# A change to a kernel

A Trainium2 kernel in Tile. Each change is traced through the code before it is run; then its result is given, and at the end why.

## The inputs

From the reference program:

~~~python
D_MODEL = 1024
BATCH = 1
SEQ = 256
DEPTH = 1
D_MIX = D_MODEL
ATT_WIDTH = D_MIX // 2
RET_WIDTH = D_MIX - ATT_WIDTH
ATT_HEADS = 8
ATT_KV_HEADS = 2
ATT_HEAD_DIM = ATT_WIDTH // ATT_HEADS
IDX_HEADS = 4
IDX_DIM = 64
TOPK_MAX = 256
Q_BLOCK = 128
RET_HEADS = 4
RET_HEAD_DIM = RET_WIDTH // RET_HEADS
RET_CHUNK = 128
ROPE_BASE = 10000.0
N_BUCKETS = 32
MAX_DISTANCE = 128
N_EXPERTS = 32
TOP_K = 4
D_FF = D_MODEL
SWIGLU_ALPHA = 1.702
SWIGLU_LIMIT = 7.0
MOE_BLOCK = 256
LN_EPS = 1e-5
DN_ALPHA = (2 * DEPTH) ** 0.25
DN_BETA = (8 * DEPTH) ** -0.25
IN_SPLITS = (ATT_WIDTH, ATT_KV_HEADS * ATT_HEAD_DIM, ATT_KV_HEADS * ATT_HEAD_DIM,
             IDX_HEADS * IDX_DIM, IDX_DIM, IDX_HEADS,
             RET_WIDTH, RET_WIDTH, RET_WIDTH, RET_WIDTH)
D_IN = sum(IN_SPLITS)
kernel_name = "dsa_retention_hybrid_moe_deepnorm"
_drawn_inputs = setup_inputs
def setup_inputs(seed: int = 0) -> dict:
    key = jax.random.key(seed)
    ks = jax.random.split(key, 20)
    f32 = jnp.float32
    D = D_MODEL
    nrm = lambda k, s: jax.random.normal(k, s, f32)
    col_scale = np.ones((D_IN,), np.float32)
    offs = np.concatenate([[0], np.cumsum(IN_SPLITS)])
    for j in (2, 8):
        col_scale[offs[j]:offs[j + 1]] = DN_BETA
    w_in = nrm(ks[3], (DEPTH, D, D_IN)) * D ** -0.5 * jnp.asarray(col_scale)
    return {
        "x": nrm(ks[0], (BATCH, SEQ, D)),
        "c": nrm(ks[1], (BATCH, D)),
        "rel_bias": nrm(ks[2], (N_BUCKETS, ATT_HEADS)) * 0.5,
        "w_ada": nrm(ks[4], (DEPTH, D, 6 * D)) * D ** -0.5 * 0.2,
        "b_ada": nrm(ks[5], (DEPTH, 6 * D)) * 0.01,
        "w_in": w_in,
        "ret_norm_g": 1.0 + 0.05 * nrm(ks[6], (DEPTH, RET_WIDTH)),
        "w_out": nrm(ks[7], (DEPTH, D_MIX, D)) * D_MIX ** -0.5 * DN_BETA,
        "ln1_g": 1.0 + 0.05 * nrm(ks[8], (DEPTH, D)),
        "ln1_b": 0.01 * nrm(ks[9], (DEPTH, D)),
        "w_router": nrm(ks[10], (DEPTH, D, N_EXPERTS)) * D ** -0.5,
        "b_router": 0.01 * nrm(ks[11], (DEPTH, N_EXPERTS)),
        "w_gate_up": nrm(ks[12], (DEPTH, N_EXPERTS, D, 2 * D_FF)) * D ** -0.5 * DN_BETA,
        "b_gate_up": 0.01 * nrm(ks[13], (DEPTH, N_EXPERTS, 2 * D_FF)),
        "w_down": nrm(ks[14], (DEPTH, N_EXPERTS, D_FF, D)) * D_FF ** -0.5 * DN_BETA,
        "b_down": 0.01 * nrm(ks[15], (DEPTH, N_EXPERTS, D)),
        "ln2_g": 1.0 + 0.05 * nrm(ks[16], (DEPTH, D)),
        "ln2_b": 0.01 * nrm(ks[17], (DEPTH, D)),
    }
def setup_inputs(seed=0):
    import zlib
    import numpy as np
    out = dict(_drawn_inputs(seed))
    spreads = {}
    factors = {'b_ada': 4.021,
     'ret_norm_g': 4.169,
     'ln1_b': 4.172,
     'b_router': 7.644,
     'b_gate_up': 25.749,
     'b_down': 8.0,
     'ln2_b': 5.761,
     'rel_bias': 2.757}
    for name, (base, spread) in spreads.items():
        noise = np.random.default_rng([zlib.crc32(name.encode()), seed]).standard_normal(out[name].shape)
        drawn = base * np.exp(spread * noise) if base else spread * noise
        out[name] = __import__('jax').numpy.asarray(drawn.astype(out[name].dtype))
    for name, factor in factors.items():
        out[name] = (out[name] * factor).astype(out[name].dtype)
    return out
~~~

## The kernel

This version passes the check below.

~~~python
import math
from contextlib import ExitStack
import numpy as np
import concourse.bass as bass
import concourse.tile as tile
from concourse import mybir
F32 = mybir.dt.float32
F32R = mybir.dt.float32r
I32 = mybir.dt.int32
AF = mybir.ActivationFunctionType
OP = mybir.AluOpType
AX = mybir.AxisListType
SEQ, D, H = 256, 1024, 8
E, FF, CAP = 32, 1024, 64
LIMIT = CAP
NEG, PICKED, PAD = -1.0e30, -3.0e38, 3.0e38
ALPHA = 2.0 ** 0.25
EPS = 1e-5
RING = 6
DBG = None
MODS = 2
SPLIT = 192
def constants():
    f = np.float32
    i = np.arange(128)
    ident = np.eye(128, dtype=f)
    flip = ident[::-1].copy()
    below = (i[:, None] < i[None, :]).astype(f)
    acausal = np.where(i[None, :] > i[:, None], f(NEG), f(0))
    inv = (f(1.0) / (f(10000.0) ** (np.arange(0, 128, 2, dtype=f) / f(128)))).astype(f)
    ang = (np.arange(SEQ, dtype=f)[:, None] * inv[None, :]).astype(f).T
    cos = np.concatenate([np.cos(ang), np.cos(ang)]).astype(f)
    sin = np.concatenate([np.sin(ang), -np.sin(ang)]).astype(f)
    cst = np.concatenate([ident, flip, below, acausal, cos, sin], 1)
    u = 255 - np.arange(384)
    n = np.maximum(u, 0)
    nf = np.maximum(n, 1).astype(f)
    large = 16 + (np.log(nf / f(16)) / f(math.log(8.0)) * f(16)).astype(np.int32)
    bucket = np.where(n < 16, n, np.minimum(large, 31))
    hot = np.zeros((33, 384), f)
    hot[bucket, np.arange(384)] = 1
    hot[:, u < 0] = 0
    hot[32, u < 0] = 1
    lg = np.log(1.0 - 2.0 ** (-5.0 - np.arange(4)))
    dec = np.zeros((1, 4 * 384))
    for h in range(4):
        dec[0, h * 384:h * 384 + 256] = np.exp(lg[h] * np.arange(256)) * 128 ** -0.5
        dec[0, h * 384 + 256:(h + 1) * 384] = np.exp(-lg[h] * i)
    return {"cst": cst.astype(f), "hot": hot, "dec": dec.astype(f)}
def layer(ctx, tc, t, out):
    nc = tc.nc
    V, A, G, T = nc.vector, nc.scalar, nc.gpsimd, nc.tensor
    keep = ctx.enter_context(tc.tile_pool(name="keep", bufs=1))
    ring = ctx.enter_context(tc.tile_pool(name="ring", bufs=RING))
    psum = ctx.enter_context(tc.tile_pool(name="psum", bufs=2, space=bass.MemoryType.PSUM))
    dram = ctx.enter_context(tc.tile_pool(name="dram", bufs=1, space=bass.MemoryType.DRAM))
    pre = ExitStack()
    wk = pre.enter_context(tc.tile_pool(name="wk", bufs=1))
    def dbg(name, ap):
        if DBG is not None and name in DBG:
            nc.gpsimd.dma_start(out=DBG[name], in_=ap)
    def ps(tag, shape=(128, 512), name=None):
        return psum.tile(list(shape), F32, name=name or "ps_" + tag, tag=tag, bufs=4 if tag == "g" else 2)
    def mm(o, l, r, start=True, stop=True):
        T.matmul(o, l, r, start=start, stop=stop)
    def sb(name, *shape, pool=None, dt=F32, bufs=1, tag=None):
        return (pool or wk).tile(list(shape), dt, name=name, tag=tag or name, bufs=bufs)
    load = nc.sync.dma_start
    small = A.dma_start
    def spare(name, i, dt=F32):
        return ring.tile([128, 2048], dt, name=name, tag=f"x{i}", bufs=1)
    def rtile():
        return ring.tile([128, 2048], F32, name="w", tag="w", bufs=RING)
    scr7 = spare("scr7", 7).rearrange("p (i c) -> p i c", i=4)
    scr8, scr9, scr10 = spare("scr8", 8), spare("scr9", 9), spare("scr10", 10)
    scr6 = spare("scr6", 6)
    ident = sb("ident", 128, 128, pool=keep)
    small(out=ident, in_=t["cst"][:, 0:128])
    c8 = sb("c8", 8, 128)
    small(out=c8, in_=t["c"].rearrange("o (k p) -> (o k) p", p=128))
    rel = sb("rel", 33, H)
    V.memset(rel[32:33], NEG)
    small(out=rel[0:32], in_=t["rel_bias"])
    hot = scr7[0:33, 0, 0:384]
    small(out=hot, in_=t["hot"])
    ones = sb("ones", 128, 128, pool=keep)
    G.memset(ones, 1.0)
    slots = sb("slots", 128, CAP, pool=keep)
    G.iota(slots, pattern=[[1, CAP]], base=1, channel_multiplier=0, allow_small_or_imprecise_dtypes=True)
    if LIMIT < CAP:
        G.memset(slots[:, LIMIT:], -1.0)
    epsc = sb("epsc", 128, 1, pool=keep)
    G.memset(epsc, EPS)
    sg = sb("sg", 8, 128)
    A.activation(sg, c8, AF.Silu)
    pc = ps("t")
    T.transpose(pc[:, 0:8], sg, ident[0:8, 0:8])
    cT = sb("cT", 128, 8, 32)
    V.tensor_copy(cT, pc[:, 0:8, None].to_broadcast([128, 8, 32]))
    mods, b_ada = {}, {}
    def mod_bias(part):
        b_ada[part] = sb("b_ada", 128, 512)
        G.memset(b_ada[part], 0.0)
        small(out=b_ada[part][0:128:32], in_=t["b_ada"][0, part * 2048:(part + 1) * 2048].rearrange("(a b) -> a b", b=512))
    def mod_step(part, k):
        if k == 0:
            mods[part] = ps("s", name="pm")
        pm = mods[part]
        w = rtile()
        load(out=w, in_=t["w_ada"][0, k * 128:(k + 1) * 128, part * 2048:(part + 1) * 2048])
        for j in range(4):
            mm(pm[32 * j:32 * j + 32], cT[:, k], w[:, j * 512:(j + 1) * 512], k == 0, k == 7)
    def mod_row(part):
        row = sb("modrow", 128, 512, pool=keep)
        V.tensor_add(row, mods[part], b_ada[part])
        return row
    def mod_cols(row, lo, n):
        pt = ps("t", (128, 4, 128), name="pmt")
        for b in range(4):
            T.transpose(pt[:, b], row[:, b * 128:(b + 1) * 128], ident)
        col = sb(f"mc{lo}{n}", 128, n, 4, bufs=2)
        V.tensor_copy(col, pt.rearrange("p b (j q) -> p j b q", q=32)[:, lo:lo + n, :, 0])
        return col
    def bcast_row(dst, row, j, add):
        pb = ps("t", name="pb")
        mm(pb, ident[:, 32 * j:32 * j + 1].to_broadcast([128, 128]), row)
        V.tensor_scalar(dst, pb, add, None, op0=OP.add)
    mod_bias(0)
    pf = ps("t")
    mm(pf[0:8, 0:384], rel, hot)
    f8 = scr7[0:8, 1, 0:384]
    V.tensor_copy(f8, pf[0:8, 0:384])
    fd = dram.tile([8, 384], F32, name="fd")
    nc.gpsimd.dma_start(out=fd, in_=f8)
    hank = sb("hank", 128, H, 256, tag="k8a")
    fap = fd[:]
    nc.gpsimd.dma_start(out=hank, in_=bass.AP(tensor=fap.tensor, offset=fap.offset, ap=[[1, 128], [384, H], [1, 256]]))
    dec = scr9[0:1, 0:1536]
    small(out=dec, in_=t["dec"])
    decay = scr8[:, 0:1024].rearrange("p (h c) -> p h c", h=4)
    for h in range(4):
        pd = ps("t", name="pd")
        mm(pd[:, 0:256], dec[:, h * 384 + 256:(h + 1) * 384], dec[:, h * 384:h * 384 + 256])
        A.activation(decay[:, h], pd[:, 0:256], AF.Copy)
    G.affine_select(decay[:, :, 0:128], decay[:, :, 0:128], pattern=[[0, 4], [1, 128]], base=0,
                    channel_multiplier=-1, compare_op=OP.is_ge, fill=0.0)
    ret_g = scr7[0:1, 2]
    small(out=ret_g, in_=t["ret_norm_g"])
    retg = scr9[:, 1536:2048]
    pb = ps("t")
    mm(pb, ones[0:1, :], ret_g)
    A.activation(retg, pb, AF.Copy)
    ln8 = sb("ln8", 16, 128)
    small(out=ln8[0:8], in_=t["ln1_g"].rearrange("o (k p) -> (o k) p", p=128))
    small(out=ln8[8:16], in_=t["ln1_b"].rearrange("o (k p) -> (o k) p", p=128))
    lnc = sb("lnc", 128, 16)
    pb = ps("t")
    T.transpose(pb[:, 0:16], ln8, ident[0:16, 0:16])
    A.activation(lnc, pb[:, 0:16], AF.Copy)
    cst = sb("cst", 128, 896)
    small(out=cst, in_=t["cst"][:, 128:1024])
    flip, below, acausal = cst[:, 0:128], cst[:, 128:256], cst[:, 256:384]
    cos, sin = cst[:, 384:640], cst[:, 640:896]
    xn = []
    for k in range(8):
        mod_step(0, k)
        if k in (3, 4):
            xs = sb(f"x{k - 3}", 128, D)
            load(out=xs, in_=t["x"][0, (k - 3) * 128:(k - 2) * 128, :])
            xn.append(xs)
    xT = []
    for b in range(8):
        if b % 2 == 0:
            xT.append(ps("g", (128, 2, 256), name="xT"))
        for s in range(2):
            T.transpose(xT[b // 2][:, b % 2, s * 128:(s + 1) * 128], xn[s][:, b * 128:(b + 1) * 128], ident)
    bias = sb("bias", 128, H, 256, pool=keep, tag="nn")
    for h in range(0, H, 2):
        pb = ps("t", (128, 2, 256), name="pbias")
        mm(pb, flip, hank[:, h:h + 2])
        A.activation(bias[:, h:h + 2], pb, AF.Copy)
    row = mod_row(0)
    ca = mod_cols(row, 0, 4)
    sha = ca[:, 0:2].rearrange("p a b -> p (a b)")
    sc1 = sb("sc1", 128, 8)
    V.tensor_scalar(sc1, ca[:, 2:4].rearrange("p a b -> p (a b)"), 1.0, None, op0=OP.add)
    hh = spare("hh", 0, F32R).rearrange("p (k t) -> p k t", k=8)
    hl = spare("hl", 1, F32R).rearrange("p (k t) -> p k t", k=8)
    for b in range(8):
        src = xT[b // 2][:, b % 2]
        if b % 2 == 0:
            f2 = sb("hfull", 128, 2, 256, bufs=2, tag="zT")
        f = f2[:, b % 2]
        A.activation(f, src, AF.Identity, bias=sha[:, b:b + 1], scale=sc1[:, b:b + 1])
        V.tensor_copy(hh[:, b], f)
        V.tensor_sub(hl[:, b], f, hh[:, b].bitcast(F32))
    queue = [(p, k) for p in (1, 2) for k in range(8)]
    def mod_next(n=1):
        for p, k in queue[:n]:
            mod_step(p, k)
        del queue[:n]
    nsplit = [0]
    def split(w, views):
        i = nsplit[0]
        nsplit[0] += 1
        hi = spare("whi", 2 + 2 * (i % 2), F32R)
        lo = spare("wlo", 3 + 2 * (i % 2), F32R)
        for src, dst in views:
            A.activation(dst(hi), src, AF.Copy)
            (G if i % 4 == 3 and i < 13 else V).tensor_tensor(dst(lo), src, dst(hi).bitcast(F32), op=OP.subtract)
        return hi, lo
    def w_in(c0, n):
        w = rtile()
        wv = w[:, 0:8 * n].rearrange("p (k c) -> p k c", k=8)
        load(out=wv, in_=t["w_in"][0, :, c0:c0 + n].rearrange("(k p) c -> p k c", p=128))
        hi, lo = split(w, [(w[:, 0:8 * n], lambda d: d[:, 0:8 * n])])
        return [d[:, 0:8 * n].rearrange("p (k c) -> p k c", k=8) for d in (hi, lo)]
    def w_in_q(r):
        w = rtile()
        wv = w.rearrange("p (k g c) -> p k g c", k=8, g=2)
        for g in range(2):
            load(out=wv[:, :, g], in_=t["w_in"][0, :, 256 * g + 64 * r:256 * g + 64 * r + 128]
                 .rearrange("(k p) c -> p k c", p=128))
        hi, lo = split(w, [(wv[:, :, :, 64 * b:64 * b + 64],
                            lambda d, b=b: d.rearrange("p (b k g c) -> p b k g c", b=2, k=8, g=2)[:, b])
                           for b in range(2)])
        return [d.rearrange("p (b k c) -> p b k c", b=2, k=8) for d in (hi, lo)]
    def proj_t(po, w, c0, m):
        hi, lo = w
        for k in range(8):
            mm(po, hi[:, k, c0:c0 + m], hh[:, k], k == 0, False)
            mm(po, hi[:, k, c0:c0 + m], hl[:, k], False, False)
        for k in range(8):
            mm(po, lo[:, k, c0:c0 + m], hh[:, k], False, k == 7)
    def proj_n(po, w, s):
        hi, lo = w
        ss = slice(s * 128, (s + 1) * 128)
        for k in range(8):
            mm(po, hh[:, k, ss], hi[:, k], k == 0, False)
            mm(po, hl[:, k, ss], hi[:, k], False, False)
        for k in range(8):
            mm(po, hh[:, k, ss], lo[:, k], False, k == 7)
    w = w_in(1024, 68)
    pk = ps("g")
    proj_t(pk[0:68, 0:256], w, 0, 68)
    w = w_in(768, 256)
    idx = scr6[:, 0:1024].rearrange("p (i c) -> p i c", i=4)
    kiT = idx[:, 2]
    V.tensor_copy(kiT[0:64], pk[0:64, 0:256])
    V.tensor_copy(kiT[64:128], pk[0:64, 0:256])
    wiT = idx[0:4, 3]
    A.activation(wiT, pk[64:68, 0:256], AF.Copy)
    pq = ps("g", (128, 2, 256), name="pq")
    for b in range(2):
        proj_t(pq[:, b], w, b * 128, 128)
    qiT = idx[:, 0:2]
    A.activation(qiT, pq, AF.Copy)
    pw = ps("t")
    for s in range(2):
        T.transpose(pw[:, 4 * s:4 * s + 4], wiT[:, s * 128:(s + 1) * 128], ident[0:4, 0:4])
    wi = sb("wi", 128, 8)
    V.tensor_scalar(wi, pw[:, 0:8], 0.0625, None, op0=OP.mult)
    score = []
    for s in range(2):
        n = 128 * (s + 1)
        rel_s = []
        for half in range(2):
            p_ = ps("g", (128, 2, 256), name="psc")
            for b in range(2):
                mm(p_[:, b, 0:n], qiT[half * 64:half * 64 + 64, b, s * 128:(s + 1) * 128],
                   kiT[half * 64:half * 64 + 64, 0:n])
            r = scr7[:, 2 * s + half].rearrange("p (b c) -> p b c", b=2)
            A.activation(r[:, :, 0:n], p_[:, :, 0:n], AF.Relu)
            rel_s.append(r)
        sc = sb(f"score{s}", 128, n)
        if s:
            G.memset(sc[:, 0:128], 0.0)
        G.tensor_copy(sc[:, n - 128:n], acausal)
        for h in range(4):
            V.scalar_tensor_tensor(sc, rel_s[h % 2][:, h // 2, 0:n], wi[:, 4 * s + h:4 * s + h + 1], sc,
                                   op0=OP.mult, op1=OP.add)
        score.append(sc)
        for r in range(8):
            best = sb("best", 128, 8, bufs=2)
            V.max(best, sc)
            V.match_replace(sc, best, sc, PICKED)
        V.tensor_scalar(sc, sc, PICKED, NEG, op0=OP.not_equal, op1=OP.mult)
    qaT = sb("qaT", 128, 4, 256, tag="k4a")
    for r in range(0, 4, 2):
        hi, lo = w_in_q(r)
        pq = ps("g", (128, 2, 256), name="pq")
        for b in range(2):
            proj_t(pq[:, b], (hi[:, b], lo[:, b]), 0, 128)
        A.activation(qaT[:, r:r + 2], pq, AF.Copy)
    mod_next()
    w = w_in(512, 256)
    pk = ps("g", (128, 2, 256), name="pk")
    for b in range(2):
        proj_t(pk[:, b], w, 128 * b, 128)
    kva = scr8[:, 1024:1536].rearrange("p (b c) -> p b c", b=2)
    A.activation(kva, pk, AF.Copy)
    kaT = kva[:, 0]
    pv = ps("t", name="pv")
    for s in range(2):
        T.transpose(pv[:, s * 128:(s + 1) * 128], kva[:, 1, s * 128:(s + 1) * 128], ident)
    va = sb("va", 128, 2, 128)
    A.activation(va, pv[:, 0:256].rearrange("p (s c) -> p s c", s=2), AF.Copy)
    rot = sb("rot", 128, 2, 4, 256, tag="k8c")
    def rotary(dst, c0, m):
        for b2 in range(2):
            mod_next(MODS)
            w = w_in(c0 + 256 * b2, 256)
            pr = ps("g", (128, 2, 256), name="pr")
            for b in range(2):
                proj_t(pr[:, b], w, b * 128, 128)
            a = scr8[:, 1536:2048].rearrange("p (b c) -> p b c", b=2)
            V.tensor_mul(a, pr, cos[:, None, :].to_broadcast([128, 2, 256]))
            o = dst[:, 2 * b2:2 * b2 + 2]
            V.tensor_mul(o[0:64], pr[64:128], sin[64:128, None, :].to_broadcast([64, 2, 256]))
            V.tensor_mul(o[64:128], pr[0:64], sin[0:64, None, :].to_broadcast([64, 2, 256]))
            G.tensor_add(o, o, a)
        return dst
    pt_ = [m[:, 0:1536].rearrange("p (r c) -> p r c", r=4) for m in (scr9, scr10)]
    def softmax(s, r):
        n = 128 * (s + 1)
        for g in range(2):
            hs = slice(64 * g, 64 * g + 64)
            h = 4 * g + r
            bm = scr7[:, g].rearrange("p (b c) -> p b c", b=2)
            G.tensor_add(bm[:, :, 0:n], bias[:, h:h + 2, 256 - n:256], score[s][:, None, :].to_broadcast([128, 2, n]))
            pl = ps("g", (128, 2, 256), name="pl")
            for b in range(2):
                mm(pl[:, b, 0:n], qaT[hs, r + b, s * 128:(s + 1) * 128], kaT[hs, 0:n])
            lg = scr7[:, 2 + g].rearrange("p (b c) -> p b c", b=2)
            V.scalar_tensor_tensor(lg[:, :, 0:n], pl[:, :, 0:n], 0.125, bm[:, :, 0:n], op0=OP.mult, op1=OP.add)
            mx = sb("mx", 128, 2, bufs=2)
            V.tensor_reduce(mx, lg[:, :, 0:n], axis=AX.X, op=OP.max, negate=True)
            sm = sb("sm", 128, 2, bufs=2)
            for b in range(2):
                A.activation(lg[:, b, 0:n], lg[:, b, 0:n], AF.Exp, bias=mx[:, b:b + 1], scale=1.0,
                             accum_out=sm[:, b:b + 1])
            V.reciprocal(sm, sm)
            for b in range(2):
                V.tensor_scalar(lg[:, b, 0:n], lg[:, b, 0:n], sm[:, b:b + 1], None, op0=OP.mult)
            pp = ps("t", (128, 2, 256), name="pp")
            for b in range(2):
                for k in range(s + 1):
                    T.transpose(pp[:, b, k * 128:(k + 1) * 128], lg[:, b, k * 128:(k + 1) * 128], ident)
            c0 = 0 if s == 0 else 128
            A.activation(pt_[g][:, r:r + 2, c0:c0 + n], pp[:, :, 0:n], AF.Copy)
    qrT = rotary(rot[:, 0], 1092, 0)
    softmax(0, 0)
    softmax(0, 2)
    krT = rotary(rot[:, 1], 1604, 2)
    softmax(1, 0)
    softmax(1, 2)
    vr = scr6[:, 0:1024].rearrange("p (s c) -> p s c", s=2)
    gr = scr6[:, 1024:2048].rearrange("p (s c) -> p s c", s=2)
    for b in range(2):
        mod_next(MODS)
        w = w_in(2116 + 256 * b, 256)
        pv = ps("g", (128, 2, 256), name="pv")
        for s in range(2):
            proj_n(pv[:, s], w, s)
        A.activation(vr[:, :, 256 * b:256 * b + 256], pv, AF.Copy)
    for b in range(2):
        mod_next(MODS)
        w = w_in(2628 + 256 * b, 256)
        pv = ps("g", (128, 2, 256), name="pv")
        for s in range(2):
            proj_n(pv[:, s], w, s)
        A.activation(gr[:, :, 256 * b:256 * b + 256], pv, AF.Silu)
    for s in range(2):
        G.tensor_mul(gr[:, s], gr[:, s], retg)
    ch = sb("ch", 128, 8, 256, tag="k8a", dt=F32R)
    pos = []
    for r in range(0, 4, 2):
        po = ps("g", (128, 2, 256), name="po")
        for b in range(2):
            for g in range(2):
                o = po[64 * g:64 * g + 64, b]
                mm(o, va[:, 0, 64 * g:64 * g + 64], pt_[g][:, r + b, 0:256], True, False)
                mm(o[:, 128:256], va[:, 1, 64 * g:64 * g + 64], pt_[g][:, r + b, 256:384], False, True)
        pos.append(po)
    at = scr9[:, 0:1536].rearrange("p (h c) -> p h c", h=4)
    for h in range(0, 4, 2):
        pa = ps("g", (128, 2, 256), name="pa")
        for b in range(2):
            mm(pa[:, b], krT[:, h + b, 0:128], qrT[:, h + b])
        V.tensor_mul(at[:, h:h + 2, 0:256], pa, decay[:, h:h + 2])
    pa = ps("g", (128, 4, 128), name="pa")
    for h in range(4):
        mm(pa[:, h], krT[:, h, 128:256], qrT[:, h, 128:256])
    V.tensor_mul(at[:, :, 256:384], pa, decay[:, :, 0:128])
    cl = sb("cl", 128, 8, 256, dt=F32R, tag="k8c")
    def cat(k, src):
        A.activation(ch[:, k:k + 2], src, AF.Copy)
        V.tensor_sub(cl[:, k:k + 2], src, ch[:, k:k + 2].bitcast(F32))
    for i in range(2):
        cat(2 * i, pos[i])
    rn = scr10[:, 0:1024].rearrange("p (s c) -> p s c", s=2)
    for s in range(2):
        po = ps("g", (128, 4, 128), name="po")
        for h in range(4):
            mm(po[:, h], at[:, h, s * 128:(s + 1) * 128], vr[:, 0, h * 128:(h + 1) * 128], True, s == 0)
            if s:
                mm(po[:, h], at[:, h, 256:384], vr[:, 1, h * 128:(h + 1) * 128], False, True)
        st = sb("st", 128, 4, 6, bufs=2)
        mv = sb("mv", 128, 4, 2, bufs=2)
        for h in range(4):
            V.bn_stats(st[:, h], po[:, h])
            V.bn_aggr(mv[:, h], st[:, h])
        sd = sb("sd", 128, 4, bufs=2)
        A.activation(sd, mv[:, :, 1], AF.Sqrt, bias=epsc)
        V.reciprocal(sd, sd)
        for h in range(4):
            V.tensor_scalar(rn[:, s, h * 128:(h + 1) * 128], po[:, h], mv[:, h, 0:1], sd[:, h:h + 1],
                            op0=OP.subtract, op1=OP.mult)
        V.tensor_mul(rn[:, s], rn[:, s], gr[:, s])
    nn = sb("nn", 128, 2, D, pool=keep, tag="nn")
    mod_bias(1)
    rowb = mod_row(1)
    mod_bias(2)
    cb = mod_cols(rowb, 2, 2)
    ga = sb("ga", 128, D, tag="k4a")
    for j in range(2):
        bcast_row(ga[:, j * 512:(j + 1) * 512], rowb, j, 1.0)
    mod_next(16)
    w_rt = sb("w_rt", 128, 8, E)
    small(out=w_rt, in_=t["w_router"][0].rearrange("(k p) e -> p k e", p=128))
    b_rt = sb("b_rt", 1, E)
    small(out=b_rt, in_=t["b_router"])
    wo = []
    for r in range(0, 4, 2):
        w = rtile()
        wv = w.rearrange("p (b c) -> p b c", b=2)
        for g in range(2):
            load(out=wv[64 * g:64 * g + 64],
                 in_=t["w_out"][0, 256 * g + 64 * r:256 * g + 64 * (r + 2), :].rearrange("(b p) c -> p b c", p=64))
        wo.append(w)
    for h in range(0, 4, 2):
        w = rtile()
        load(out=w.rearrange("p (b c) -> p b c", b=2), in_=t["w_out"][0, 512 + 128 * h:512 + 128 * (h + 2), :]
             .rearrange("(b p) c -> p b c", p=128))
        wo.append(w)
    b_gu = sb("b_gu", 128, 512, pool=keep)
    small(out=b_gu, in_=t["b_gate_up"][0].rearrange("e (a b) -> (e a) b", b=512))
    rows_ = sb("rows_", 128, 512, pool=keep)
    b_dn = rows_[0:64]
    small(out=b_dn, in_=t["b_down"][0].rearrange("e (a b) -> (e a) b", b=512))
    for i, n in enumerate(("ln1_g", "ln1_b", "ln2_g", "ln2_b")):
        small(out=rows_[64 + 2 * i:66 + 2 * i], in_=t[n].rearrange("o (a b) -> (o a) b", b=512))
    rowc = mod_row(2)
    cc = mod_cols(rowc, 0, 2)
    ha = sb("ha", 128, 8, pool=keep)
    hb = sb("hb", 128, 8, pool=keep)
    tmp8 = sb("tmp8", 128, 8)
    V.tensor_scalar(tmp8, cc.rearrange("p a b -> p (a b)"), 1.0, None, op0=OP.add)
    V.tensor_mul(ha, tmp8, lnc[:, 0:8])
    V.tensor_mul(hb, tmp8, lnc[:, 8:16])
    V.tensor_add(hb, hb, cb.rearrange("p a b -> p (a b)"))
    w_ha = sb("w_ha", 128, 8, E)
    V.tensor_tensor(w_ha, w_rt, ha[:, :, None].to_broadcast([128, 8, E]), op=OP.mult)
    def out_proj(ks, s, j):
        ss, js = slice(s * 128, (s + 1) * 128), slice(j * 512, (j + 1) * 512)
        for k in ks:
            hi, lo = [d.rearrange("p (b c) -> p b c", b=2)[:, k % 2, js] for d in wos[k // 2]]
            mm(pz[s][j], ch[:, k, ss], hi, k == 0, False)
            mm(pz[s][j], cl[:, k, ss], hi, False, False)
            mm(pz[s][j], ch[:, k, ss], lo, False, k == 7)
    def out_all(k2):
        for s in range(2):
            for j in range(2):
                out_proj((2 * k2, 2 * k2 + 1), s, j)
    def split_wo(k2):
        wos.append(split(wo[k2], [(wo[k2], lambda d: d)]))
    pz = [[ps("g", name="pz") for _ in range(2)] for _ in range(2)]
    wos = []
    split_wo(0)
    split_wo(1)
    out_all(0)
    for h in (0, 2):
        pp = ps("t", (128, 2, 256), name="pp")
        for b in range(2):
            for s in range(2):
                T.transpose(pp[:, b, s * 128:(s + 1) * 128], rn[:, s, (h + b) * 128:(h + b + 1) * 128], ident)
        cat(4 + h, pp)
    split_wo(2)
    out_all(1)
    split_wo(3)
    out_all(2)
    part = sb("part", 128, 2, E)
    V.tensor_reduce(part[:, 0], w_ha.rearrange("p k e -> p e k"), axis=AX.X, op=OP.add)
    w_hb = sb("w_hb", 128, 8, E)
    V.tensor_tensor(w_hb, w_rt, hb[:, :, None].to_broadcast([128, 8, E]), op=OP.mult)
    V.tensor_reduce(part[:, 1], w_hb.rearrange("p k e -> p e k"), axis=AX.X, op=OP.add)
    pw = ps("s", (128, 2, 256), name="pw")
    mm(pw[:, 0, 0:E], ones, part[:, 0])
    mm(pw[:, 1, 0:E], ones, part[:, 1], True, False)
    mm(pw[:, 1, 0:E], ones[0:1, :], b_rt, False, True)
    sums = sb("sums", 128, 2, E)
    A.activation(sums, pw[:, :, 0:E], AF.Copy)
    lgt = sb("lgt", 128, 2, 36, pool=keep)
    G.memset(lgt[:, :, 0:4], PAD)
    top = sb("top", 128, 2, 8, pool=keep)
    rest = sb("rest", 128, 2, 36, pool=keep)
    msk = sb("msk", 128, 2, E, pool=keep)
    for s in range(2):
        st = sb("lst", 128, 2, 6, bufs=2)
        pr = ps("s")
        z = nn[:, s]
        for j in range(2):
            js = slice(j * 512, (j + 1) * 512)
            out_proj((6, 7), s, j)
            V.tensor_mul(z[:, js], pz[s][j], ga[:, js])
            V.scalar_tensor_tensor(z[:, js], xn[s][:, js], ALPHA, z[:, js], op0=OP.mult, op1=OP.add)
            pn = ps("t", (128, 4, 128), name="pn")
            for b in range(4):
                T.transpose(pn[:, b], z[:, j * 512 + b * 128:j * 512 + (b + 1) * 128], ident)
            zT = sb("zT", 128, 4, 128, bufs=2)
            A.activation(zT, pn, AF.Copy)
            V.bn_stats(st[:, j], z[:, js])
            for b in range(4):
                k = 4 * j + b
                mm(pr[:, 0:E], zT[:, b], w_ha[:, k], k == 0, k == 7)
        mv = sb("lmv", 128, 2, bufs=2)
        V.bn_aggr(mv, st)
        sd = sb("lsd", 128, 2, bufs=2)
        A.activation(sd[:, 0:1], mv[:, 1:2], AF.Sqrt, bias=epsc)
        V.reciprocal(sd[:, 0:1], sd[:, 0:1])
        V.tensor_scalar(sd[:, 1:2], mv[:, 0:1], -1.0, None, op0=OP.mult)
        lraw = sb("lraw", 128, E, bufs=2)
        V.scalar_tensor_tensor(lraw, sums[:, 0], sd[:, 1:2], pr[:, 0:E], op0=OP.mult, op1=OP.add)
        V.scalar_tensor_tensor(lgt[:, s, 4:36], lraw, sd[:, 0:1], sums[:, 1], op0=OP.mult, op1=OP.add)
        V.max(top[:, s], lgt[:, s])
        V.match_replace(rest[:, s], top[:, s], lgt[:, s], PICKED)
        V.tensor_scalar(msk[:, s], rest[:, s, 4:36], PICKED, None, op0=OP.is_equal)
        V.tensor_mul(sd[:, 1:2], sd[:, 0:1], sd[:, 1:2])
        A.activation(z, z, AF.Identity, bias=sd[:, 1:2], scale=sd[:, 0:1])
    dbg("nn", nn)
    prk = ps("s", (128, 2, 256), name="prk")
    mm(prk[:, 0, 0:E], below, msk[:, 0])
    mm(prk[:, 1, 0:E], ones, msk[:, 0], True, False)
    mm(prk[:, 1, 0:E], below, msk[:, 1], False, True)
    rk = sb("rk", 128, 2, E, pool=keep)
    V.scalar_tensor_tensor(rk, prk[:, :, 0:E], 1.0, msk, op0=OP.add, op1=OP.mult)
    gate = sb("gate", 128, 2, E, pool=keep)
    def finish_routing():
        nv0 = sb("nv0", 128, 2, pool=keep)
        den = sb("den", 128, 2, pool=keep)
        V.tensor_scalar(nv0, top[:, :, 4], -1.0, None, op0=OP.mult)
        for s in range(2):
            A.activation(gate[:, s], lgt[:, s, 4:36], AF.Exp, bias=nv0[:, s:s + 1], scale=1.0)
            V.scalar_tensor_tensor(gate[:, s], gate[:, s], 1.0, msk[:, s], op0=OP.mult, op1=OP.mult,
                                   accum_out=den[:, s:s + 1])
        V.reciprocal(den, den)
        for s in range(2):
            V.tensor_scalar(gate[:, s], gate[:, s], den[:, s:s + 1], None, op0=OP.mult)
        V.scalar_tensor_tensor(late, rk, float(LIMIT) + 0.5, gate, op0=OP.is_gt, op1=OP.mult)
        nc.gpsimd.dma_start(out=late_d.rearrange("(s p) e -> p s e", p=128), in_=late)
        most = sb("most", 128, 1, pool=keep)
        V.tensor_reduce(most, rk, axis=AX.XY, op=OP.max)
        pm = ps("s")
        T.transpose(pm[0:1, 0:128], most, ident)
        V.tensor_reduce(most[0:1], pm[0:1, 0:128], axis=AX.X, op=OP.max)
        V.tensor_scalar(over, most[0:1], float(LIMIT) + 0.5, None, op0=OP.is_gt)
    late = sb("late", 128, 2, E, pool=keep)
    late_d = dram.tile([256, E], F32, name="late_d")
    over = sb("over", 1, 1, pool=keep, dt=I32)
    gf = sb("gf", 128, D, pool=keep)
    pre.close()
    mk = ctx.enter_context(tc.tile_pool(name="mk", bufs=2))
    acc = mk.tile([128, 2, D], F32, name="acc", bufs=1)
    def rows(i, scale):
        r = mk.tile([128, D], F32, name="lnrow", tag="y", bufs=3)
        for j in range(2):
            pb = ps("s", name="pb")
            mm(pb, ident[64:72, 64 + 2 * i + j:65 + 2 * i + j].to_broadcast([8, 128]), rows_[64:72])
            A.activation(r[:, j * 512:(j + 1) * 512], pb, AF.Copy, scale=scale)
        return r
    def residual():
        g, b = rows(0, ALPHA), rows(1, ALPHA)
        for s in range(2):
            G.tensor_mul(acc[:, s], nn[:, s], g)
            G.tensor_add(acc[:, s], acc[:, s], b)
    nslot = [0]
    def slot():
        i = nslot[0] % (RING + 11)
        nslot[0] += 1
        return rtile() if i < RING else spare("w", (0, 1, 8, 7, 9, 6, 10, 2, 3, 4, 5)[i - RING])
    def load_up(e):
        ws = []
        for k in range(8):
            w = slot()
            load(out=w, in_=t["w_gate_up"][0, e, k * 128:(k + 1) * 128, :])
            ws.append(w)
        return ws
    def load_down(e):
        ws = []
        for i in range(4):
            w = slot().rearrange("p (j c) -> p j c", j=2)
            load(out=w, in_=down_rows(e, i))
            ws.append(w)
        return ws
    def load_down_last(e):
        ws = [slot().rearrange("p (j c) -> p j c", j=2) for _ in range(4)]
        for c in range(2):
            cs = slice(c * 512, (c + 1) * 512)
            for i in range(4):
                for js in ((slice(0, 1), slice(1, 2)) if c == 1 and i == 3 else (slice(0, 2),)):
                    load(out=ws[i][:, js, cs], in_=down_rows(e, i)[:, js, cs])
        return ws
    def down_rows(e, i):
        return t["w_down"][0, e, i * 256:(i + 1) * 256, :].rearrange("(p j) c -> p j c", j=2)
    def dispatch(pair):
        e = 2 * pair
        oh = mk.tile([128, 2, 2, CAP], F32, name="oh")
        for s in range(2):
            V.tensor_tensor(oh[:, s], slots[:, None, :].to_broadcast([128, 2, CAP]),
                            rk[:, s, e:e + 2, None].to_broadcast([128, 2, CAP]), op=OP.is_equal)
        xe = mk.tile([128, 8, 128], F32, name="xe")
        for b4 in range(0, 8, 4):
            pg = ps("t", (128, 4, 128), name="pg")
            for b in range(4):
                i = b4 + b
                for s in range(2):
                    mm(pg[:, b], nn[:, s, i * 128:(i + 1) * 128], oh[:, s].rearrange("p e c -> p (e c)"),
                       s == 0, s == 1)
            for b in range(4):
                i = b4 + b
                if b % 2 == 0:
                    V.tensor_scalar(xe[:, i], pg[:, b], ha[:, i:i + 1], hb[:, i:i + 1], op0=OP.mult, op1=OP.add)
                else:
                    A.activation(xe[:, i], pg[:, b], AF.Identity, bias=hb[:, i:i + 1], scale=ha[:, i:i + 1])
        return xe, oh
    def weigh(pair, oh):
        e = 2 * pair
        for s in range(2):
            V.tensor_tensor(oh[:, s], oh[:, s], gate[:, s, e:e + 2, None].to_broadcast([128, 2, CAP]), op=OP.mult)
        po = ps("t", name="pohT")
        for s in range(2):
            T.transpose(po[:, s * 128:(s + 1) * 128], oh[:, s].rearrange("p e c -> p (e c)"), ident)
        ohT = mk.tile([128, 256], F32, name="ohT")
        A.activation(ohT, po[:, 0:256], AF.Copy)
        return ohT
    def swiglu(act, pg, pu):
        g = mk.tile([128, 512], F32, name="sw_g")
        s = mk.tile([128, 512], F32, name="sw_s", bufs=1)
        u = mk.tile([128, 512], F32, name="sw_u")
        V.tensor_scalar(g, pg, 7.0, None, op0=OP.min)
        A.activation(s, g, AF.Sigmoid, scale=1.702)
        V.tensor_scalar(u, pu, 7.0, -7.0, op0=OP.min, op1=OP.max)
        V.tensor_mul(g, g, s)
        V.scalar_tensor_tensor(act, u, 1.0, g, op0=OP.add, op1=OP.mult)
    def up(e, xe, ws):
        pg, pu = ps("g", name="pgate"), ps("g", name="pup")
        x0 = (e % 2) * CAP
        for k in range(8):
            w = ws[k]
            for q, p_ in ((0, pg), (2, pu)):
                for c in range(2):
                    mm(p_[64 * c:64 * c + 64], xe[:, k, x0:x0 + CAP], w[:, (q + c) * 512:(q + c + 1) * 512],
                       k == 0, False)
        for q, p_ in ((0, pg), (2, pu)):
            for c in range(2):
                r = 4 * e + q + c
                mm(p_[64 * c:64 * c + 64], ident[:, r:r + 1].to_broadcast([128, CAP]), b_gu, False, True)
        act = mk.tile([128, 512], F32, name="act")
        swiglu(act, pg, pu)
        return act
    def act_t(act, aT):
        pa = ps("t", (128, 4, 128), name="pact")
        for i in range(2):
            for j in range(2):
                T.transpose(pa[:, 2 * i + j], act[:, 256 * i + j:256 * i + j + 255:2], ident)
        A.activation(aT, pa, AF.Copy)
        return aT
    def down_bias(py, e):
        for c in range(2):
            r = 2 * e + c
            mm(py[64 * c:64 * c + 64], ident[0:64, r:r + 1].to_broadcast([64, CAP]), b_dn, True, False)
    def down_part(py, aT, w, i):
        for j in range(2):
            a = aT[:, 2 * (i % 2) + j, 64 * (i // 2):64 * (i // 2) + 64]
            for c in range(2):
                mm(py[64 * c:64 * c + 64], a, w[:, j, c * 512:(c + 1) * 512], False, i == 3 and j == 1)
    def down_out(py, e, y):
        o = (e % 2) * CAP
        for c in range(2):
            V.tensor_mul(y[o:o + CAP, c], py[64 * c:64 * c + 64], gf[64 * c:64 * c + 64, c * 512:(c + 1) * 512])
    def down(e, act, y, ws):
        aT = act_t(act, mk.tile([128, 4, 128], F32, name="aT"))
        py = ps("s", name="py")
        down_bias(py, e)
        for i in range(4):
            down_part(py, aT, ws[i], i)
        down_out(py, e, y)
    def scatter(y, ohT):
        for s in range(2):
            for c in range(2):
                p_ = ps("s", name="psc")
                mm(p_, ohT[:, s * 128:(s + 1) * 128], y[:, c])
                o = acc[:, s, c * 512:(c + 1) * 512]
                V.tensor_add(o, o, p_)
    def otile():
        nslot[0] += 1
        return spare("w", (6, 10, 2, 3, 4, 5)[nslot[0] % 6])
    def overflow():
        with tc.For_i(0, E) as e:
            bgd = rows_[96:102]
            nc.sync.dma_start(out=bgd[0:4], in_=t["b_gate_up"][0, bass.ds(e, 1), :].rearrange("e (a b) -> (e a) b", b=512))
            nc.sync.dma_start(out=bgd[4:6], in_=t["b_down"][0, bass.ds(e, 1), :].rearrange("e (a b) -> (e a) b", b=512))
            gc = mk.tile([128, 2], F32, name="ov_gc", bufs=1)
            nc.sync.dma_start(out=gc, in_=late_d.rearrange("(s p) e -> p s e", p=128)[:, :, bass.ds(e, 1)]
                              .rearrange("p s e -> p (s e)"))
            for s in range(2):
                h2T = mk.tile([128, 8, 128], F32, name="xe")
                for b4 in range(0, 8, 4):
                    pn = ps("t", (128, 4, 128), name="pn")
                    for b in range(4):
                        i = b4 + b
                        T.transpose(pn[:, b], nn[:, s, i * 128:(i + 1) * 128], ident)
                        V.tensor_scalar(h2T[:, i], pn[:, b], ha[:, i:i + 1], hb[:, i:i + 1], op0=OP.mult, op1=OP.add)
                p4 = [ps("g", name="ov_p") for _ in range(4)]
                for k in range(8):
                    w = otile()
                    nc.sync.dma_start(out=w, in_=t["w_gate_up"][0, bass.ds(e, 1), k * 128:(k + 1) * 128, :]
                                      .rearrange("e p c -> p (e c)"))
                    for q in range(4):
                        mm(p4[q], h2T[:, k], w[:, q * 512:(q + 1) * 512], k == 0, False)
                for q in range(4):
                    mm(p4[q], ident[96:102, 96 + q:97 + q].to_broadcast([6, 128]), bgd, False, True)
                aTs = []
                for c in range(2):
                    act = mk.tile([128, 512], F32, name="act")
                    swiglu(act, p4[c], p4[2 + c])
                    aTs.append(act_t(act, mk.tile([128, 4, 128], F32, name="aT")))
                py = [ps("s", name="py") for _ in range(2)]
                for i in range(4):
                    w = otile().rearrange("p (j c) -> p j c", j=2)
                    nc.sync.dma_start(out=w, in_=t["w_down"][0, bass.ds(e, 1), i * 256:(i + 1) * 256, :]
                                      .rearrange("e (p j) c -> p (e j) c", j=2))
                    for j in range(2):
                        for c in range(2):
                            mm(py[c], aTs[i // 2][:, 2 * (i % 2) + j], w[:, j, c * 512:(c + 1) * 512],
                               i == 0 and j == 0, False)
                for c in range(2):
                    mm(py[c], ident[96:102, 100 + c:101 + c].to_broadcast([6, 128]), bgd, False, True)
                    tm = mk.tile([128, 512], F32, name="sw_g")
                    V.tensor_mul(tm, py[c], gf[:, c * 512:(c + 1) * 512])
                    o = acc[:, s, c * 512:(c + 1) * 512]
                    V.scalar_tensor_tensor(o, tm, gc[:, s:s + 1], o, op0=OP.mult, op1=OP.add)
    xe, oh = dispatch(0)
    for j in range(2):
        bcast_row(gf[:, j * 512:(j + 1) * 512], rowc, 2 + j, 1.0)
    finish_routing()
    ohT = weigh(0, oh)
    acts, ys = {}, {}
    for e in range(E - 1):
        wu = load_up(e)
        wd = load_down(e - 1) if e else None
        if e % 2 == 0:
            y = mk.tile([128, 2, 512], F32, name="y", bufs=3)
        acts[e] = up(e, xe, wu), y, ohT
        if e == 0:
            residual()
        if e % 2 == 1:
            xe, oh = dispatch(e // 2 + 1)
            ohT = weigh(e // 2 + 1, oh)
        if e:
            a, yp, op = acts.pop(e - 1)
            down(e - 1, a, yp, wd)
            if e % 2 == 0:
                scatter(yp, op)
    wu = load_up(E - 1)
    wd = load_down(E - 2)
    wl = load_down_last(E - 1)
    g2, b2 = rows(2, 1.0), rows(3, 1.0)
    a, y, ohT = acts.pop(E - 2)
    aT = spare("aT", 9).rearrange("p (e i c) -> p e i c", e=4, i=4)
    act_t(a, aT[:, 0])
    act_t(up(E - 1, xe, wu), aT[:, 1])
    r = nc.values_load(over[0:1, 0:1], min_val=0, max_val=1)
    with tc.If(r > 0):
        overflow()
    ctx.enter_context(tc.manual_schedule())
    st = [mk.tile([128, 2, 6], F32, name="fst") for _ in range(2)]
    mv = mk.tile([128, 2, 2], F32, name="fmv")
    sd = mk.tile([128, 2, 2], F32, name="fsd")
    qs = [slice(64 * q, 64 * q + 64) for q in range(2)]
    halves = [slice(0, 512), slice(512, 1024)]
    p1 = [[ps("g", name="p1") for _ in range(2)] for _ in range(2)]
    def quarter(c, q):
        return slice(c * 512 + q * 256, c * 512 + q * 256 + 256)
    def last_bias(c):
        py = ps("s", name="py")
        row = 2 * (E - 1) + c
        for q in range(2):
            mm(py[qs[q], 0:256], ident[0:64, row:row + 1].to_broadcast([64, CAP]), b_dn[:, quarter(0, q)], True, False)
        return py
    def last_part(c, i):
        for j in range(2):
            for q in range(2):
                mm(pl[c][qs[q], 0:256], aT[:, 1, 2 * (i % 2) + j, 64 * (i // 2):64 * (i // 2) + 64],
                   wl[i][:, j, quarter(c, q)], False, i == 3 and j == 1)
    def last_out(c):
        for q in range(2):
            V.tensor_mul(y[CAP:, c, quarter(0, q)], pl[c][qs[q], 0:256], gf[qs[q], quarter(c, q)])
    def x1_acc(s, c):
        mm(p1[s][c], ident, acc[:, s, halves[c]], True, False)
    def x1_scatter(s, c):
        mm(p1[s][c], ohT[:, s * 128:(s + 1) * 128], y[:, c], False, True)
        V.bn_stats(st[s][:, c], p1[s][c])
    def norm(s, c, lo=0, hi=512):
        o, cs = acc[:, s, c * 512 + lo:c * 512 + hi], slice(c * 512 + lo, c * 512 + hi)
        V.scalar_tensor_tensor(o, p1[s][c][:, lo:hi], mv[:, s, 0:1], g2[:, cs], op0=OP.subtract, op1=OP.mult)
        V.scalar_tensor_tensor(o, o, sd[:, s, 0:1], b2[:, cs], op0=OP.mult, op1=OP.add)
    def norm_pool(s, c, lo=0, hi=512):
        o, cs = acc[:, s, c * 512 + lo:c * 512 + hi], slice(c * 512 + lo, c * 512 + hi)
        A.activation(o, p1[s][c][:, lo:hi], AF.Identity, bias=sd[:, s, 1:2], scale=sd[:, s, 0:1])
        G.tensor_mul(o, o, g2[:, cs])
        G.tensor_add(o, o, b2[:, cs])
    def spread(s):
        V.reciprocal(sd[:, s, 0:1], sd[:, s, 0:1])
        V.scalar_tensor_tensor(sd[:, s, 1:2], mv[:, s, 0:1], -1.0, sd[:, s, 0:1], op0=OP.mult, op1=OP.mult)
    def store(s, c, queue):
        queue.dma_start(out=out[0, s * 128:(s + 1) * 128, halves[c]], in_=acc[:, s, halves[c]])
    py = ps("s", name="py")
    down_bias(py, E - 2)
    for i in range(4):
        down_part(py, aT[:, 0], wd[i], i)
        x1_acc(i // 2, i % 2)
    down_out(py, E - 2, y)
    pl = [last_bias(c) for c in range(2)]
    for i in range(4):
        last_part(0, i)
    last_out(0)
    last_part(1, 0)
    for s in range(2):
        x1_scatter(s, 0)
        last_part(1, 1 + s)
    last_part(1, 3)
    last_out(1)
    x1_scatter(0, 1)
    V.bn_aggr(mv[:, 0], st[0])
    A.activation(sd[:, 0, 0:1], mv[:, 0, 1:2], AF.Sqrt, bias=epsc)
    x1_scatter(1, 1)
    spread(0)
    norm_pool(0, 0)
    V.bn_aggr(mv[:, 1], st[1])
    A.activation(sd[:, 1, 0:1], mv[:, 1, 1:2], AF.Sqrt, bias=epsc)
    norm(0, 1)
    store(0, 1, nc.sync)
    spread(1)
    norm_pool(1, 0, 0, SPLIT)
    norm(1, 0, SPLIT)
    norm(1, 1)
    store(0, 0, nc.scalar)
    store(1, 0, nc.scalar)
    store(1, 1, nc.sync)
_INS = ["x", "c", "rel_bias", "w_ada", "b_ada", "w_in", "ret_norm_g", "w_out", "ln1_g", "ln1_b", "w_router",
        "b_router", "w_gate_up", "b_gate_up", "w_down", "b_down", "ln2_g", "ln2_b"]
def kernel(**inputs):
    import concourse.bacc as bacc
    from concourse.bass_utils import run_bass_kernel_spmd
    nc = bacc.Bacc("TRN2", target_bir_lowering=False, num_devices=1)
    arrays = {f"in_{n}": np.ascontiguousarray(inputs[n]) for n in _INS}
    arrays.update({f"in_{n}": a for n, a in constants().items()})
    aps = {n[3:]: nc.dram_tensor(n, a.shape, mybir.dt.from_np(a.dtype), kind="ExternalInput").ap()
           for n, a in arrays.items()}
    out = nc.dram_tensor("out_0", (1, SEQ, D), F32, kind="ExternalOutput").ap()
    with tile.TileContext(nc) as tc:
        with ExitStack() as ctx:
            layer(ctx, tc, aps, out)
    r = run_bass_kernel_spmd(nc, [arrays], core_ids=[0])
    return r.results[0]["out_0"]
~~~

## The check

Each version is built for the chip and then run in the instruction-level simulator with its race detector on. The run must end, and the outputs must be finite and agree with the reference within bounds. A version can fail by a data race, a semaphore race, a deadlock, NaN or inf, wrong values, a read of memory that it has not written, or a refusal by the build. The simulator fills memory that was never written with NaN and refuses most reads of bytes that still belong to an earlier tile. Tile gives a tile its slot at its first write; tiles of one tag take their slots in the order in which the code first writes them, while other ready work may be reordered; a deadlock over slots is found when the kernel is built. The race detector takes semaphore waits and drains, with what follows from them, as order. Queue order serves between TensorE's matmuls and transposes, except in the row-tile case below; on another engine it does not order a compute instruction's write after an earlier compute instruction's read, whatever the distance. It also counts as data races, when nothing orders them, two engines on one PSUM bank and 32-partition quadrant, reads included; two matmuls from different row tiles of one tiling mode into one bank and quadrant; and two Pool instructions in which different Q7 cores both read or both write the same 16 partitions, the cores being counted from each operand's start partition. A wait on an engine's compute instruction covers its earlier compute instructions. Most reads of SBUF or PSUM bytes last written under another tensor's name are refused, padding included.

## Change 1, to the kernel above

~~~diff
--- before.py
+++ after.py
@@ -704,7 +704,7 @@
                 V.tensor_add(o, o, p_)
     def otile():
         nslot[0] += 1
-        return spare("w", (6, 10, 2, 3, 4, 5)[nslot[0] % 6])
+        return spare("w", (0, 1, 8, 7)[nslot[0] % 4])
     def overflow():
         with tc.For_i(0, E) as e:
             bgd = rows_[96:102]
@@ -714,7 +714,8 @@
             nc.sync.dma_start(out=gc, in_=late_d.rearrange("(s p) e -> p s e", p=128)[:, :, bass.ds(e, 1)]
                               .rearrange("p s e -> p (s e)"))
             for s in range(2):
-                h2T = mk.tile([128, 8, 128], F32, name="xe")
+                scr = spare("ov", 9)
+                h2T = scr[:, 0:1024].rearrange("p (k c) -> p k c", k=8)
                 for b4 in range(0, 8, 4):
                     pn = ps("t", (128, 4, 128), name="pn")
                     for b in range(4):
@@ -732,7 +733,7 @@
                     mm(p4[q], ident[96:102, 96 + q:97 + q].to_broadcast([6, 128]), bgd, False, True)
                 aTs = []
                 for c in range(2):
-                    act = mk.tile([128, 512], F32, name="act")
+                    act = scr[:, 1024 + 512 * c:1536 + 512 * c]
                     swiglu(act, p4[c], p4[2 + c])
                     aTs.append(act_t(act, mk.tile([128, 4, 128], F32, name="aT")))
                 py = [ps("s", name="py") for _ in range(2)]
@@ -774,22 +775,17 @@
                 scatter(yp, op)
     wu = load_up(E - 1)
     wd = load_down(E - 2)
-    wl = load_down_last(E - 1)
-    g2, b2 = rows(2, 1.0), rows(3, 1.0)
-    a, y, ohT = acts.pop(E - 2)
-    aT = spare("aT", 9).rearrange("p (e i c) -> p e i c", e=4, i=4)
-    act_t(a, aT[:, 0])
-    act_t(up(E - 1, xe, wu), aT[:, 1])
     r = nc.values_load(over[0:1, 0:1], min_val=0, max_val=1)
+    n = nslot[0]
     with tc.If(r > 0):
         overflow()
+    nslot[0] = n
     ctx.enter_context(tc.manual_schedule())
     st = [mk.tile([128, 2, 6], F32, name="fst") for _ in range(2)]
     mv = mk.tile([128, 2, 2], F32, name="fmv")
     sd = mk.tile([128, 2, 2], F32, name="fsd")
     qs = [slice(64 * q, 64 * q + 64) for q in range(2)]
     halves = [slice(0, 512), slice(512, 1024)]
-    p1 = [[ps("g", name="p1") for _ in range(2)] for _ in range(2)]
     def quarter(c, q):
         return slice(c * 512 + q * 256, c * 512 + q * 256 + 256)
     def last_bias(c):
@@ -825,15 +821,28 @@
         V.scalar_tensor_tensor(sd[:, s, 1:2], mv[:, s, 0:1], -1.0, sd[:, s, 0:1], op0=OP.mult, op1=OP.mult)
     def store(s, c, queue):
         queue.dma_start(out=out[0, s * 128:(s + 1) * 128, halves[c]], in_=acc[:, s, halves[c]])
+    wl = load_down_last(E - 1)
+    act, y, ohT = acts.pop(E - 2)
+    aT = spare("aT", 9).rearrange("p (e i c) -> p e i c", e=4, i=4)
+    act_t(act, aT[:, 0])
+    g2, b2 = rows(2, 1.0), rows(3, 1.0)
+    act = up(E - 1, xe, wu)
+    p1 = [[ps("g", name="p1") for _ in range(2)] for _ in range(2)]
     py = ps("s", name="py")
     down_bias(py, E - 2)
     for i in range(4):
         down_part(py, aT[:, 0], wd[i], i)
-        x1_acc(i // 2, i % 2)
+        if i == 0:
+            act_t(act, aT[:, 1])
+        else:
+            x1_acc(*((0, 1), (1, 1), (1, 0))[i - 1])
     down_out(py, E - 2, y)
-    pl = [last_bias(c) for c in range(2)]
+    pl = [last_bias(0)]
     for i in range(4):
         last_part(0, i)
+        if i == 2:
+            x1_acc(0, 0)
+            pl.append(last_bias(1))
     last_out(0)
     last_part(1, 0)
     for s in range(2):
~~~

### Trace

1. Hunks in order.
 - `otile` draws from tags x0, x1, x8, x7 instead of x6, x10, x2 to x5.
 - In `overflow`, `h2T` moves from the mk tag `xe` to columns 0:1024 of a tile `scr` of tag x9, and the two `act` tiles move to `scr` columns 1024:1536 and 1536:2048.
 - Before the `If`, `load_down_last`, `rows(2)`, `rows(3)`, the pop, both `act_t` and `up(E - 1)` go. `nslot[0]` is saved and restored around the `If`.
 - `p1` is allocated later.
 - After the `store` definition, the removed work returns under `manual_schedule`. The second `act_t` sits after `down_part(…, 0)`, `x1_acc` runs in the order (0,1), (1,1), (1,0), (0,0), and `pl` grows in two steps.

2. Slot count. The loop over e = 0..30 takes 31·8 + 30·4 = 368 slots, and 368 mod 17 = 11. `load_up(31)` takes i = 11..16, 0, 1: tags x6, x10, x2, x3, x4, x5 and two of ring `w`. `load_down(30)` takes i = 2..5, the other four ring slots. The counter is then 380, mod 17 = 6.

3. Do the overflow tiles hit weights that are now live across the `If`? `wu` and `wd` hold x6, x10, x2..x5 and all six ring slots. `otile` returns only x0, x1, x8, x7, and `scr` is x9. The sets are disjoint. With the old list this would have collided, and the list changed with the move.

4. Who held x0, x1, x8, x7, x9 before? Slots 363..367: k = 7 of `load_up(30)` and the four tiles of `load_down(29)`. Their readers, `up(30)` and `down(29)`, stand in the last loop trip, before the `If`. Nothing later in the code reads them, so each one-slot tag can be released.

5. `load_down_last(31)` after the `If`: without `nslot[0] = n` the traced body would have added 2·12 = 24. Restored to 380, it takes i = 6..9: x0, x1, x8, x7. `aT` takes x9. This matches the earlier assignment and avoids `wu` and `wd`. The last `otile` and `scr` readers are all inside the `If`.

6. `scr` shape and lifetime. 1024 + 2·512 = 2048 columns fit exactly. For c = 0 the slice is 1024:1536, for c = 1 it is 1536:2048. `swiglu` writes all 512 columns and `act_t` reads start 256i+j, step 2, 128 elements, within them. `h2T` is written for i = 0..7 before `mm(p4[q], h2T[:, k], …)`. For s = 1 a new x9 tile is first written after the s = 0 transposes in code order, so its release does not depend on a later instruction.

7. Other tags live at the `If`. `xe` of pair 15 is still needed by `up(31)`, and overflow no longer allocates `xe`. `acts[30]` is still needed, and overflow no longer allocates `act`. The two `oh` tiles and `ohT` are untouched. `y` of pair 15 is not yet written. Overflow takes four `g` banks, and `up(30)`'s pair was read by its `swiglu`, so all four can be had. `t` and `s` have no live tile: `pact` and `py` of expert 29 and the scatter banks have been read. mk `aT` was consumed in `down(29)`.

8. `y` tag, three buffers: `g2`, `b2`, then `y` of pair 15, whose first write is `down_out(py, E - 2, y)`. They need the slots of earlier pairs, the newest being pair 14, whose `scatter(yp, op)` ran at e = 30. Three needed, three free.

9. Fixed order now covers more code; can a slot wait on a later release?
 - `t`: one `pact` for act 30, one for act 31. Each is read by the Copy directly behind it.
 - `g`: `pgate` and `pup` take two. `x1_acc(0,1)` and `(1,1)` take the other two. `(1,0)` and `(0,0)` need the banks of `pgate` and `pup`, whose readers are the two `tensor_scalar` min lines of `swiglu`, earlier in the code. This closes. First-write order differs from the order of the `tile()` calls, but the slot comes at the first write.
 - `s`: four `pb` from `rows`, each read at once by ScalarE. Then `py`, then `last_bias(0)`: two banks. `last_bias(1)` needs a third, and `down_out(py, E - 2, y)`, the reader of `py`, is already issued. No cycle.

10. Names. `last_part(0, i)` indexes `pl[0]` only, and `pl[1]` is appended at i == 2, before `last_part(1, 0)`. `wl`, `aT`, `y`, `ohT`, `g2`, `b2` are bound before their first call. The popped `ohT` is the one `weigh(15, oh)` returned at e = 29.

11. Is each `p1` started before `x1_scatter`? i = 1, 2, 3 give (0,1), (1,1), (1,0), and (0,0) follows `last_part(0, 2)`. The first scatter is (0,0), after `last_part(1, 0)`. All four are started once, each in a full 512-column bank of its own, so no start clears another group's bits, which the Trainium skill's PSUM page gives as a bank-wide effect.

12. `aT[:, 1]` is written by the Copy after `down_part` 0, and first read by `last_part(0, 0)`. `down_part` reads `aT[:, 0]`, disjoint columns. `x1_acc` reads `acc` after the conditional additions, so the overflow contribution is still included.

13. Banks reused from `rows` (K = 8 at row 64) by `down_bias` (K = 64 at row 0): different row tiles. The reuse follows the ScalarE read of `pb`, which itself waits for the matmul, so the two writes are separated by completed work. Within `py`, K = 64 is followed by K = 128, in quadrants written just as in `down`.

14. `rows_[96:102]` is written in overflow. `rows` now reads `rows_[64:72]` afterwards, other partitions. `b_dn` is 0:64. Both stay intact.

15. Weighing. No certain fault appears. The riskiest new access is overflow's x9 and x0/x1/x8/x7 use while `wu` and `wd` stay live over the conditional. It is closed by the new tuple in `otile` together with `nslot[0] = n`. The residual risk is the builder's handling of a longer manually ordered region. The forecast is a pass.

Verdict before the run: it passes the check (chance of passing: 87 in 100).

### Result

The version passed the check.

## Why change 1 passed

A near version deadlocked:

~~~text
DeadlockException: Deadlock detected!
Tile xe_5636 (needed by I-5619, BassTileConditionalBlock from kernel.py::779) is waiting for a slot of tag 'xe' (without tag= or offset=, a tile's tag is its name) of pool 'mk' (bufs=2); only 1 of that tag's slots is held (by xe_5407), but this control-flow block can't start until as many are free as its body uses.
If the tiles on a line above must be live at the same time, raise bufs= for their tag or give some of them another tag.
  line 880, in kernel: with tile.TileContext(nc) as tc:
~~~

From that version to this one:

~~~diff
--- before.py
+++ after.py
@@ -705,5 +705,5 @@
     def otile():
         nslot[0] += 1
-        return spare("w", (0, 1, 8, 7, 9)[nslot[0] % 5])
+        return spare("w", (0, 1, 8, 7)[nslot[0] % 4])
     def overflow():
         with tc.For_i(0, E) as e:
@@ -715,5 +715,6 @@
                               .rearrange("p s e -> p (s e)"))
             for s in range(2):
-                h2T = mk.tile([128, 8, 128], F32, name="xe")
+                scr = spare("ov", 9)
+                h2T = scr[:, 0:1024].rearrange("p (k c) -> p k c", k=8)
                 for b4 in range(0, 8, 4):
                     pn = ps("t", (128, 4, 128), name="pn")
@@ -733,5 +734,5 @@
                 aTs = []
                 for c in range(2):
-                    act = mk.tile([128, 512], F32, name="act")
+                    act = scr[:, 1024 + 512 * c:1536 + 512 * c]
                     swiglu(act, p4[c], p4[2 + c])
                     aTs.append(act_t(act, mk.tile([128, 4, 128], F32, name="aT")))
~~~

The change moves `up(E - 1, xe, wu)` and both `act_t` calls behind the `If`. The `xe` tile of pair 15 and the activation of expert 30 therefore stay live across it. In the kernel before the change those calls stood ahead of the `If` and released both tiles.

The message gives the deciding rule: the block "can't start until as many are free as its body uses". In the near version `h2T = mk.tile([128, 8, 128], F32, name="xe")` ran for s = 0 and 1, so the body used both `xe` slots. `xe_5407`, likely pair 15's, held one, and its reader comes only after the block.

Here `h2T` and both `act` views lie in `scr = spare("ov", 9)`, so the body takes no slot of either tag. The `act` tag would likely have blocked as well; the message names only `xe`.

x9 was last filled by `load_down(29)` and read in `down(29)`, ahead of the block, and `otile` no longer uses it. `otile` is left with x0, x1, x8, x7, while `wu` and `wd` hold x6, x10, x2 to x5 and the six ring slots. `nslot[0] = n` then sends `wl` to x0, x1, x8, x7. Left at 404, the counter would start at i = 13, tag x2, which `wu` holds (not run).

On a chip. No chip run of this version is shown, and a pass in the simulator leaves that open.

The trace in hindsight. The forecast was right. Step 7 decided it: "overflow no longer allocates `xe`", and the same for `act`. It did not state the whole-body slot rule that the near version's message gives. Recounted: 368 mod 17 = 11, 380 mod 17 = 6, slots 363 to 367 are i = 6 to 10, and the traced body draws 2·12 = 24. The pass settles, for the build and the simulator, the doubt left in step 15 about the longer `manual_schedule` region, and the slot order of step 9.

To carry over. When work is moved from before a Tile conditional to after it, list the tiles it keeps live and check, tag by tag, that the block's body still finds as many free slots as it uses, since the block waits for them before it starts.
